# A change to a kernel

A Trainium2 kernel in raw Bass. Each change is traced through the code before it is run; then its result is given, and at the end why.

## The inputs

From the reference program:

~~~python
D_MODEL = 1024
BATCH = 1
SEQ = 256
DEPTH = 2
DEC_BATCH = 1
DEC_SEQ = 256
PAST_LEN = 128
CHUNK = 128
A_GROUPS = 8
A_WIDTH = D_MODEL
A_GROUP_DIM = A_WIDTH // A_GROUPS
B_HEADS = 8
B_HEAD_DIM = D_MODEL // (2 * B_HEADS)
B_WIDTH = B_HEADS * 2 * B_HEAD_DIM
Q_BLOCK = 128
ATTN_SCALE = B_HEAD_DIM ** -0.5
N_BUCKETS = 32
MAX_DIST = 128
D_FF = 2816
CONV_W = 3
EPS = 1e-6
SPLITS = (A_WIDTH, 2 * A_WIDTH, 2 * A_WIDTH + B_WIDTH, 2 * A_WIDTH + 2 * B_WIDTH,
          2 * A_WIDTH + 3 * B_WIDTH, 2 * A_WIDTH + 3 * B_WIDTH + D_MODEL)
IN_COLS = 2 * A_WIDTH + 3 * B_WIDTH + 2 * D_MODEL
kernel_name = "hybrid_sgu_diffattn_encoder"
_drawn_inputs = setup_inputs
def setup_inputs(seed: int = 0) -> dict:
    key = jax.random.key(seed)
    ks = jax.random.split(key, 20)
    f32 = jnp.float32
    nrm = lambda k, shape, scale: jax.random.normal(k, shape, f32) * scale
    return {
        "x_prompt": nrm(ks[0], (BATCH, SEQ, D_MODEL), 1.0),
        "x_sample": nrm(ks[1], (DEC_BATCH, DEC_SEQ, D_MODEL), 1.0),
        "rel_bias": nrm(ks[2], (N_BUCKETS, B_HEADS), 0.5),
        "g_mix": 1.0 + nrm(ks[3], (DEPTH, D_MODEL), 0.02),
        "w_in": nrm(ks[4], (DEPTH, D_MODEL, IN_COLS), D_MODEL ** -0.5),
        "sgu_g": 1.0 + nrm(ks[5], (DEPTH, A_WIDTH), 0.02),
        "sgu_w": nrm(ks[6], (DEPTH, A_GROUPS, CHUNK, CHUNK), 0.5 * CHUNK ** -0.5),
        "sgu_b": 1.0 + nrm(ks[7], (DEPTH, A_GROUPS, CHUNK), 0.1),
        "lam_qk": nrm(ks[8], (DEPTH, 4, B_HEAD_DIM), 0.1),
        "sub_g": 1.0 + nrm(ks[9], (DEPTH, 2 * B_HEAD_DIM), 0.02),
        "w_br": nrm(ks[10], (DEPTH, 2, A_WIDTH, D_MODEL), A_WIDTH ** -0.5),
        "w_out": nrm(ks[11], (DEPTH, D_MODEL, D_MODEL), D_MODEL ** -0.5),
        "g_ffn": 1.0 + nrm(ks[12], (DEPTH, D_MODEL), 0.02),
        "w_up": nrm(ks[13], (DEPTH, D_MODEL, 2 * D_FF), D_MODEL ** -0.5),
        "conv_w": nrm(ks[14], (DEPTH, CONV_W, 2 * D_FF), CONV_W ** -0.5),
        "conv_b": nrm(ks[15], (DEPTH, 2 * D_FF), 0.02),
        "w_down": nrm(ks[16], (DEPTH, D_FF, D_MODEL), D_FF ** -0.5),
        "g_final": 1.0 + nrm(ks[17], (D_MODEL,), 0.02),
    }
def setup_inputs(seed=0):
    import zlib
    import numpy as np
    out = dict(_drawn_inputs(seed))
    spreads = {}
    factors = {'sgu_g': 8.0, 'sub_g': 5.281, 'g_ffn': 3.088, 'conv_b': 2.908, 'g_final': 2.869}
    for name, (base, spread) in spreads.items():
        noise = np.random.default_rng([zlib.crc32(name.encode()), seed]).standard_normal(out[name].shape)
        drawn = base * np.exp(spread * noise) if base else spread * noise
        out[name] = __import__('jax').numpy.asarray(drawn.astype(out[name].dtype))
    for name, factor in factors.items():
        out[name] = (out[name] * factor).astype(out[name].dtype)
    return out
~~~

## The kernel

This version passes the check below. Parts that the changes do not touch are left out, as marked.

~~~python
import math
import numpy as np
import concourse.bass as bass
from concourse import mybir
F32 = mybir.dt.float32
F32R = mybir.dt.float32r
ALU = mybir.AluOpType
ACT = mybir.ActivationFunctionType
AX = mybir.AxisListType
P = 128
D_MODEL = 1024
KT = D_MODEL // P
SEQ = 256
REQS = 2
N = REQS * SEQ
TOK = N // P
DEPTH = 2
HEADS = 8
GROUPS = 8
D_FF = 2816
FT = D_FF // P
CONV_W = 3
EPS = 1e-6
N_BUCKETS = 32
MAX_DIST = 128
ATTN_SCALE = 64 ** -0.5
CW = 256
PAIRS = D_MODEL // CW
FSLOT = D_FF // CW
DCH = [(0, 8), (8, 7), (15, 7)]
COL_U, COL_VA, COL_Q, COL_K, COL_VB, COL_GA, COL_GB = (D_MODEL * i for i in range(7))
S_R = 0
S_U = S_R + 4 * PAIRS
S_M1 = S_U + PAIRS
S_M2 = S_M1 + 2 * PAIRS
S_O = S_M2 + 2 * PAIRS
S_F = S_O + PAIRS
S_D = S_F + 2 * FSLOT
SLOTS = S_D + 3 * PAIRS
HALVES = 2 * SLOTS
EVACS = 2 * S_D + 2 * PAIRS
UNITS = 4 * HEADS
assert SLOTS % 2 == 0
def kd(s):
    s %= SLOTS
    return KD_BESIDE if 4 <= s < S_M1 else KD_FIRST if s < 4 else KD_REST
KD_FIRST, KD_BESIDE, KD_REST = 4, 1, 3
C_CONV = 0
C_NEXT = 4 * 2 * FT
C_FFN = C_NEXT + KT
C_FIRST = C_FFN + KT
C_SUB = C_FIRST + KT
C_ONE = C_SUB + 1
C_LAM = C_ONE + 1
C_SUBS = C_LAM + 1
NPAR = C_SUBS + 1
ROWS2 = C_ONE - P
def lam_init(layer):
    return 0.8 - 0.6 * math.exp(-0.3 * layer)
def bucket_onehot():
    f = np.float32
    half = N_BUCKETS // 2
    exact = half // 2
    rel = np.arange(-(SEQ - 1), SEQ)
    dist = np.abs(rel)
    big = exact + (np.log(np.maximum(dist, 1).astype(f) / f(exact)) / f(math.log(MAX_DIST / exact))
                   * f(half - exact)).astype(np.int32)
    bucket = np.where(rel > 0, half, 0) + np.where(dist < exact, dist, np.minimum(big, half - 1))
    return (bucket[None, :] == np.arange(N_BUCKETS)[:, None]).astype(f)
def encoder_kernel(nc, x_prompt, x_sample, rel_bias, g_mix, w_in, sgu_g, sgu_w, sgu_b, lam_qk, sub_g,
                   w_br, w_out, g_ffn, w_up, conv_w, conv_b, w_down, g_final, y_prompt, y_sample):
    onehot = nc.inline_tensor(bucket_onehot(), "bucket_onehot")
    x_spill = nc.dram_tensor("x_spill", [P, KT, N], F32, kind="Internal")
    bias_rows = nc.dram_tensor("bias_rows", [HEADS, P, 2 * SEQ], F32, kind="Internal")
    KB = 1024
    first_byte = -(-nc.sbuf_base // 64) * 64
    def sb(name, at_kb, shape, dt=F32):
        return nc.alloc_sbuf_tensor_at(name, shape, dt, offset=first_byte + int(at_kb * KB))
# ... lines 79 to 85 left out
    def small(name, shape):
        t = nc.alloc_sbuf_tensor_at(name, shape, F32, offset=first_byte + small_at[0])
        small_at[0] += -(-4 * math.prod(shape[1:]) // 32) * 32
        assert small_at[0] <= 87 * KB
        return t
# ... lines 91 to 96 left out
    eps = small("eps", [P, 1])
    neg_max = [small(f"neg_max{i}", [P, 2]) for i in range(2)]
    exp_sum = [small(f"exp_sum{i}", [P, 2]) for i in range(2)]
    map_wt = [small(f"map_wt{i}", [P, 2]) for i in range(2)]
    va_sq = small("va_sq", [P, TOK, PAIRS])
    va_rms = small("va_rms", [P, TOK])
    conv_par = small("conv_par", [P, 4, 2, 2])
    lam_s = small("lam_s", [P, DEPTH, 2])
    lam_e = small("lam_e", [P, DEPTH, 2])
    va = sb("va", 87, [P, PAIRS, TOK, CW])
    half_m = sb("half_m", 87, [P, KT, N])
    yb_hi = sb("yb_hi", 103, [P, HEADS, N], F32R)
    yb_lo = sb("yb_lo", 119, [P, HEADS, N], F32R)
    m_hi = sb("m_hi", 103, [P, KT, N], F32R)
    m_lo = sb("m_lo", 119, [P, KT, N], F32R)
    q_st = [sb(f"q_st{i}", kb, [P, 2, N], F32R) for i, kb in enumerate((163, 131, 151))]
    k_hi = [sb(f"k_hi{i}", kb, [P, 2, N], F32R) for i, kb in enumerate((195, 135, 155))]
    k_lo = [sb(f"k_lo{i}", kb, [P, 2, N], F32R) for i, kb in enumerate((199, 139, 159))]
    qk_f32 = [sb(f"qk_f32_{i}", 115 + 2 * i, [P, N]) for i in range(2)]
    v_tok = [sb(f"v_tok{i}", 143 + 4 * i, [P, TOK, CW]) for i in range(2)]
    x_res = sb("x_res", 135, [P, KT, N])
    u_t = sb("u_t", 151, [P, KT, N])
    bias_t = sb("bias_t", 167, [P, HEADS, 3 * P])
    logit = [sb(f"logit{i}", 179 + 2 * i, [P, 2, SEQ]) for i in range(2)]
    attn = [sb(f"attn{i}", 183 + i, [P, SEQ]) for i in range(2)]
    attn_t = [sb(f"attn_t{i}", 185 + 2 * i, [P, 2, SEQ]) for i in range(2)]
    head_o = sb("head_o", 189, [P, N])
    head_sq = sb("head_sq", 191, [P, N])
    head_rms = sb("head_rms", 193, [P, N])
    sgu_raw = sb("sgu_raw", 167, [P, GROUPS, P])
    sgu_t = sb("sgu_t", 203, [P, GROUPS, P])
    gain_b = sb("gain_b", 135, [P, D_MODEL])
    sbias_b = sb("sbias_b", 139, [P, GROUPS, P])
# ... lines 130 to 138 left out
    g_hi = sb("g_hi", 87, [P, FT, N], F32R)
    g_lo = sb("g_lo", 151, [P, FT, N], F32R)
    up = [sb(f"up{i}", 131 + 2 * i, [P, REQS, SEQ]) for i in range(2)]
    conv = [sb(f"conv{i}", 195 + 2 * i, [P, REQS, SEQ]) for i in range(2)]
    act = [sb(f"act{i}", 199 + 2 * i, [P, REQS, SEQ]) for i in range(2)]
    gated = [sb(f"gated{i}", 203 + 2 * i, [P, N]) for i in range(2)]
    x_tok = sb("x_tok", 103, [P, TOK, D_MODEL])
    par_rows = sb("par_rows", 151, [P, DEPTH, 2, P])
    lam_in = sb("lam_in", 153, [P, DEPTH, 4, 64])
    lam_pr = sb("lam_pr", 155, [P, DEPTH, 2, 64])
    buckets = sb("buckets", 157, [N_BUCKETS, 2 * SEQ - 1])
    table = sb("table", 159, [N_BUCKETS, HEADS])
    bias_v = sb("bias_v", 187, [HEADS, 2 * SEQ])
    gain_fin = sb("gain_fin", 199, [P, D_MODEL])
    y_tok = sb("y_tok", 151, [P, TOK, D_MODEL])
    bank = [nc.alloc_psum_tensor(f"bank{i}", [P, 512], F32) for i in range(8)]
    PAR_BANK = 4
    LOGIT, TRANS, HEAD = 4, 6, 7
    def f32(ap):
        return ap.bitcast(F32)
    sem = nc.alloc_semaphore
    ident_ok = sem("ident_ok")
    consts = sem("consts")
    raw_in = [sem(f"raw_in{i}") for i in range(2)]
    hi_split = sem("hi_split")
    lo_vector = sem("lo_vector")
    lo_pool = sem("lo_pool")
    proj_done = sem("proj_done")
    evacuated = sem("evacuated")
    xg_hi_ok, xg_lo_ok = sem("xg_hi_ok"), sem("xg_lo_ok")
    sq_ok = sem("sq_ok")
    sum_ok = sem("sum_ok")
    ss_done = sem("ss_done")
    log_ok, rms_ok = sem("log_ok"), sem("rms_ok")
    rms_t, rms_col_ok = sem("rms_t"), sem("rms_col_ok")
    par_ok = sem("par_ok")
    qk_hi_ok = sem("qk_hi_ok")
    qk_lo_vector = sem("qk_lo_vector")
    k_lo_pool = sem("k_lo_pool")
    spilled, reloaded = sem("spilled"), sem("reloaded")
    bias_in, sguw_in, sgu_in = sem("bias_in"), sem("sguw_in"), sem("sgu_in")
    sguw_t, sguw_ok = sem("sguw_t"), sem("sguw_ok")
    qk_done, biased, max_ok, exp_ok = sem("qk_done"), sem("biased"), sem("max_ok"), sem("exp_ok")
    recip_ok, wt_ok, map1_ok, attn_ok = sem("recip_ok"), sem("wt_ok"), sem("map1_ok"), sem("attn_ok")
    trans_done, attn_t_ok, pv_done = sem("trans_done"), sem("attn_t_ok"), sem("pv_done")
    head_o_ok, head_sq_ok, head_ss = sem("head_o_ok"), sem("head_sq_ok"), sem("head_ss")
    head_ln_ok, head_rms_ok, head_y_ok = sem("head_ln_ok"), sem("head_rms_ok"), sem("head_y_ok")
    yb_hi_ok, yb_lo_ok = sem("yb_hi_ok"), sem("yb_lo_ok")
    va_sq_ok, va_sum_ok, va_ln_ok, va_rms_ok = sem("va_sq_ok"), sem("va_sum_ok"), sem("va_ln_ok"), sem("va_rms_ok")
    va_n_ok, mixed, mix_b_ok, mix_y_ok = sem("va_n_ok"), sem("mixed"), sem("mix_b_ok"), sem("mix_y_ok")
    ya_hi_ok, ya_lo_ok = sem("ya_hi_ok"), sem("ya_lo_ok")
    gate_ok, merged_ok, m_hi_ok, m_lo_ok = sem("gate_ok"), sem("merged_ok"), sem("m_hi_ok"), sem("m_lo_ok")
    conv_par_ok, conv1_ok, conv0_ok, conv2_ok = sem("conv_par_ok"), sem("conv1_ok"), sem("conv0_ok"), sem("conv2_ok")
    act_ok, gated_ok, g_hi_ok, g_lo_ok = sem("act_ok"), sem("gated_ok"), sem("g_hi_ok"), sem("g_lo_ok")
# ... lines 193 to 198 left out
    Y_ORDER = range(TOK)
    Y_BANKS = (4, 5, 6, 0, 1)
    PAR_LOADS = 7
    SETUP_EVACS = KT
    def evac_n(l, e):
        return l * EVACS + (SETUP_EVACS + e + 1)
    def slot_evac(s, half):
        return 2 * s + half
    def down_evac(pair, half):
        return 2 * S_D + 2 * pair + half
    def proj_n(l, s, half, off=0):
        return l * HALVES + off + (2 * s + half + 1)
    def units(i):
        return i // 4, (i // 2) % 2, i % 2
# ... lines 213 to 215 left out
    def _(sp):
# ... lines 217 to 219 left out
        with sp.Fori(0, DEPTH) as l:
            def load(s, src, off=0, n=8):
                sp.wait_ge(lo_vector, l * SLOTS + off + (s + 1))
                sp.wait_ge(lo_pool, l * SLOTS + off + (s + 1))
                sp.dma_start(raw[s % 2][:, 0:n, :], src).then_inc(raw_in[s % 2], 16)
            def block_of(w, col, kt=(0, 8)):
                v = w[bass.ds(l, 1)].rearrange("a (t p) c -> p (a t) c", p=P)
                return v[:, kt[0]:kt[0] + kt[1], bass.ds(col, CW)]
# ... lines 228 to 247 left out
            sbias_row = sgu_b[bass.ds(l, 1)].rearrange("a g t -> (a g t)").partition_broadcast(P)
            sp.wait_ge(qk_done, l * UNITS + UNITS)
            sp.dma_start(gain_b[:, :], gain_row)\
              .then_inc(sgu_in, 16)
# ... lines 252 to 267 left out
            with sp.Fori(0, PAIRS // 2) as j:
                for n in range(2):
                    for c, kt in enumerate(DCH):
                        load(S_D + 3 * n + c, block_of(w_down, (2 * j + n) * CW, kt), off=6 * j, n=kt[1])
        sp.wait_ge(lo_vector, DEPTH * SLOTS + 1)
# ... lines 273 to 276 left out
        sp.wait_ge(spilled, 16 * DEPTH)
        for n, t in enumerate(Y_ORDER):
            sp.wait_ge(y_ok[n % 2], n // 2 + 1)
            y = (y_prompt, y_sample)[t // 2]
            sp.dma_start(y[0, (t % 2) * P:(t % 2 + 1) * P, :], y_tok[:, t, :]).then_inc(y_out, 16)
        sp.wait_ge(y_out, 16 * TOK)
    @block.gpsimd
    def _(pool):
        nc.gpsimd.memset(ident[:, :], 0.0).then_inc(ident_ok, 1)
        pool.wait_ge(ident_ok, 1)
        nc.gpsimd.affine_select(out=ident[:, :], in_=ident[:, :], compare_op=ALU.not_equal, fill=1.0, base=0,
                                pattern=[[-1, P]], channel_multiplier=1).then_inc(ident_ok, 1)
        nc.gpsimd.memset(junk[:, :], 0.0).then_inc(lo_pool, 2)
        def add_squares(norm):
            for m in range(1, KT):
                pool.wait_ge(sq_ok, norm * KT + (m + 1))
                if m == 1:
                    nc.gpsimd.tensor_tensor(sq_sum[:, :], sq[0][:, :], sq[1][:, :], ALU.add).then_inc(sum_ok, 1)
                else:
                    pool.wait_ge(sum_ok, norm * (KT - 1) + (m - 1))
                    nc.gpsimd.tensor_tensor(sq_sum[:, :], sq_sum[:, :], sq[m % 2][:, :], ALU.add)\
                      .then_inc(sum_ok, 1)
                yield m
        for m in add_squares(0):
            if m == 1:
                pool.wait_ge(hi_split, 2)
                nc.gpsimd.tensor_tensor(w_lo[0][:, kd(0):, :], raw[0][:, kd(0):, :], f32(w_hi[0][:, kd(0):, :]), ALU.subtract)\
                  .then_inc(lo_pool, 1)
        with pool.Fori(0, DEPTH) as l:
            def split(s, off=0, n=8):
                p_ = s % 2
                pool.wait_ge(hi_split, 2 * (l * SLOTS + off) + 2 * (s + 1))
                nc.gpsimd.tensor_tensor(w_lo[p_][:, kd(s):n, :], raw[p_][:, kd(s):n, :], f32(w_hi[p_][:, kd(s):n, :]),
                                        ALU.subtract).then_inc(lo_pool, 1)
            def k_parts(p, half):
                t, hi, lo = qk_f32[half], k_hi[(2 * p + half) % 3], k_lo[(2 * p + half) % 3]
                pool.wait_ge(qk_hi_ok, l * 16 + 4 * p + (half + 3))
                for m in range(2):
                    rows = slice(64 * m, 64 * m + 64)
                    nc.gpsimd.tensor_tensor(lo[rows, m, :], t[rows, :], f32(hi[rows, m, :]), ALU.subtract)\
                      .then_inc(k_lo_pool, 1)
                    pool.wait_ge(k_lo_pool, l * 16 + 4 * p + (2 * half + m + 1))
            split(1)
            for p in range(PAIRS):
                split(4 * p + 2)
                k_parts(p, 0)
                split(4 * p + 3)
                k_parts(p, 1)
                split(4 * p + 4)
                split(4 * p + 5)
            split(S_U + 2)
            split(S_U + 3)
            with pool.Fori(0, (S_O - S_M1) // 2) as t:
                for n in range(2):
                    split(S_M1 + n, off=2 * t)
            sums = add_squares(2 * l + 1)
            for n in range(PAIRS + 2):
                split(S_O + n)
                for _ in range((0, 0, 1, 2, 2, 2)[n]):
                    next(sums)
            with pool.Fori(1, FSLOT) as i:
                for n in range(2):
                    split(S_F + n, off=2 * i)
# ... lines 340 to 350 left out
    def _(sc):
        def norm_operands(norm, m, ready, scale, first=False):
            sc.wait_ge(evacuated, ready)
            nc.scalar.activation(xg_hi[:, m, :], x_res[:, m, :], ACT.Identity, scale=scale).then_inc(xg_hi_ok, 1)
            if m >= 2:
                sc.wait_ge(sum_ok, norm * (KT - 1) + max(1, m - 2))
            elif not first:
                sc.wait_ge(sum_ok, norm * (KT - 1))
            nc.scalar.activation(sq[m % 2][:, :], x_res[:, m, :], ACT.Square).then_inc(sq_ok, 1)
        def split_slot(l, s, off=0, n=8, free=True):
            sc.wait_ge(raw_in[s % 2], (l * SLOTS + off) * 8 + 16 * (s // 2 + 1))
            if free:
                sc.wait_ge(proj_done, proj_n(l, s - 2, 1, 2 * off))
            nc.scalar.activation(w_hi[s % 2][:, 0:kd(s), :], raw[s % 2][:, 0:kd(s), :], ACT.Copy).then_inc(hi_split, 1)
            nc.scalar.activation(w_hi[s % 2][:, kd(s):n, :], raw[s % 2][:, kd(s):n, :], ACT.Copy).then_inc(hi_split, 1)
        def norm_rms(norm):
            sc.wait_ge(ss_done, norm + 1)
            nc.scalar.activation(ln_buf[:, :], bank[HEAD][:, :], ACT.Ln, scale=1.0 / D_MODEL, bias=eps[:, :])\
              .then_inc(log_ok, 1)
            sc.wait_ge(log_ok, norm + 1)
            nc.scalar.activation(rms[:, :], ln_buf[:, :], ACT.Exp, scale=-0.5).then_inc(rms_ok, 1)
        for l in range(DEPTH):
            cw = conv_w[l].rearrange("j (t p) -> (j t) p", p=P)
            nxt = g_mix[l + 1] if l + 1 < DEPTH else g_final
            rows = [(cw, CONV_W * 2 * FT), (conv_b[l].rearrange("(t p) -> t p", p=P), 2 * FT),
                    (nxt.rearrange("(t p) -> t p", p=P), KT), (g_ffn[l].rearrange("(t p) -> t p", p=P), KT),
                    (g_mix[l].rearrange("(t p) -> t p", p=P), KT), (sub_g[l:l + 1, :], 1)]
            at = 0
            for src, n in rows:
                done = 0
                while done < n:
# ... lines 382 to 397 left out
        nc.scalar.activation(lam_e[:, :, :], lam_s[:, :, :], ACT.Exp).then_inc(lam_e_ok, 1)
        sc.wait_ge(setup_c, 2 * DEPTH + 1)
        nc.scalar.dma_start(bias_rows.ap()[:, :, 0:2 * SEQ - 1],
                            bias_v[:, 0:2 * SEQ - 1].unsqueeze(1).to_broadcast([HEADS, P, 2 * SEQ - 1]))\
          .then_inc(bias_out, 16)
        with sc.Fori(0, DEPTH) as l:
            def split(s, off=0, n=8, free=True):
                split_slot(l, s, off, n, free)
            def qk_hi(p, o):
                h, t = 2 * p + o % 2, qk_f32[o % 2]
                sc.wait_ge(evacuated, evac_n(l, slot_evac(S_R + 4 * p + o // 2, o % 2)))
                if h >= 3:
                    sc.wait_ge(qk_done, l * UNITS + 4 * (h - 2))
                if (p, o) == (0, 3):
                    sc.wait_ge(spilled, l * 16 + 16)
                for m in range(2):
                    rows, other = slice(64 * m, 64 * m + 64), slice(64 - 64 * m, 128 - 64 * m)
                    dst = (q_st if o < 2 else k_hi)[h % 3]
                    last = nc.scalar.activation(dst[rows, m, :], t[rows, :], ACT.Copy)
                    if o >= 2:
                        last = nc.scalar.activation(dst[other, m, :], t[rows, :], ACT.Copy)
                last.then_inc(qk_hi_ok, 1)
            def exps(r, i):
                a = 8 * r + i
                sc.wait_ge(max_ok, l * UNITS + a + 1)
                for m in range(2):
                    nc.scalar.activation(logit[i % 2][:, m, :], logit[i % 2][:, m, :], ACT.Exp,
                                         bias=neg_max[i % 2][:, m:m + 1],
                                         accum_out=exp_sum[i % 2][:, m:m + 1]).then_inc(exp_ok, 1)
            def turned(r, i):
                a, j, (_h, _r, qt) = 8 * r + i, i // 2, units(i)
                sc.wait_ge(trans_done, l * UNITS + a + 1)
                if 4 * r + j >= 2 and qt == 0:
                    sc.wait_ge(pv_done, l * 16 + 4 * r + j - 1)
                nc.scalar.activation(attn_t[j % 2][:, :, qt * P:(qt + 1) * P],
                                     bank[TRANS][:, 0:2 * P].rearrange("p (k q) -> p k q", k=2), ACT.Copy)\
                  .then_inc(attn_t_ok, 1)
            def head_out(h):
                if h:
                    sc.wait_ge(yb_lo_ok, l * HEADS + h)
                sc.wait_ge(pv_done, l * 16 + 2 * h + 2)
                nc.scalar.activation(head_o[:, :], bank[HEAD][:, :], ACT.Copy).then_inc(head_o_ok, 1)
                sc.wait_ge(head_o_ok, l * HEADS + h + 1)
                nc.scalar.activation(head_sq[:, :], head_o[:, :], ACT.Square).then_inc(head_sq_ok, 1)
            def head_norm(h):
                sc.wait_ge(head_ss, l * HEADS + h + 1)
                nc.scalar.activation(head_rms[:, :], bank[HEAD][:, :], ACT.Ln, scale=1.0 / P, bias=eps[:, :])\
                  .then_inc(head_ln_ok, 1)
                sc.wait_ge(head_ln_ok, l * HEADS + h + 1)
                nc.scalar.activation(head_rms[:, :], head_rms[:, :], ACT.Exp, scale=-0.5).then_inc(head_rms_ok, 1)
            def head_hi(h):
                sc.wait_ge(head_y_ok, l * HEADS + h + 1)
                nc.scalar.activation(yb_hi[:, h, :], head_o[:, :], ACT.Copy).then_inc(yb_hi_ok, 1)
            def va_squares(p, half):
                sc.wait_ge(evacuated, evac_n(l, slot_evac(S_R + 4 * p + 3, half)))
                for t in (2 * half, 2 * half + 1):
                    n = 4 * p + t
                    if n:
                        sc.wait_ge(va_sq_ok, l * 16 + n)
                    nc.scalar.activation(junk[:, :], va[:, p, t, :], ACT.Square,
                                         accum_out=va_sq[:, t, p:p + 1]).then_inc(va_sq_ok, 1)
            def attention_window(r, i):
                if r and i < 2:
                    turned(r - 1, 6 + i)
                if i >= 2:
# ... lines 463 to 513 left out
            def sigmoid(s, off, half):
                sc.wait_ge(evacuated, evac_n(l, slot_evac(s, half)) + 2 * off)
                nc.scalar.activation(gate[half][:, :], gate[half][:, :], ACT.Sigmoid).then_inc(gate_ok, 1)
            def gating_hi(j, half):
                sc.wait_ge(mix_y_ok, l * 8 + j * 2 + (half + 1))
                nc.scalar.activation(ya_hi[:, bass.ds(2 * j + half, 1), :].rearrange("p a n -> p (a n)"),
                                     mix[half][:, :], ACT.Copy).then_inc(ya_hi_ok, 1)
            split(S_M1 + 1)
            turned(PAIRS - 1, 6)
# ... lines 523 to 539 left out
            with sc.Fori(0, PAIRS) as j:
# ... lines 541 to 544 left out
                for half in range(2):
                    sc.wait_ge(merged_ok, l * 8 + j * 2 + (half + 1))
                    nc.scalar.activation(m_hi[:, bass.ds(2 * j + half, 1), :].rearrange("p a n -> p (a n)"),
                                         merged[half][:, :], ACT.Copy).then_inc(m_hi_ok, 1)
            for n in range(PAIRS):
                split(S_O + n + 1)
# ... lines 551 to 553 left out
            def conv_centre(ab, i, half):
                sc.wait_ge(evacuated, evac_n(l, slot_evac(S_F + ab, half)) + 4 * i)
                if (ab, half) == (0, 0):
                    sc.wait_ge(conv_par_ok, l * FSLOT + i + 1)
                nc.scalar.activation(conv[half][:, :, :], up[half][:, :, :], ACT.Identity,
                                     bias=conv_par[:, 3, ab, half:half + 1],
                                     scale=conv_par[:, 1, ab, half:half + 1]).then_inc(conv1_ok, 1)
# ... lines 561 to 576 left out
            def gated_hi(i, half):
                sc.wait_ge(gated_ok, (l * FSLOT + i) * 2 + (half + 1))
                nc.scalar.activation(g_hi[:, bass.ds(2 * i + half, 1), :].rearrange("p a n -> p (a n)")
                                     if not isinstance(i, int) else g_hi[:, 2 * i + half, :],
                                     gated[half][:, :], ACT.Copy).then_inc(g_hi_ok, 1)
            mlp(0, first=True)
            with sc.Fori(1, FSLOT) as i:
# ... lines 584 to 599 left out
        for t in Y_ORDER[1::2]:
            nc.scalar.activation(y_tok[:, t, :], y_tok[:, t, :], ACT.Copy, scale=rms_col[:, t:t + 1]).then_inc(y_ok[1], 1)
    @block.vector
    def _(ve):
# ... lines 604 to 606 left out
        def take_parameters(l):
            for b in range(2):
                ve.wait_ge(par_t, 2 * l + b + 1)
                n = P if b == 0 else ROWS2
                nc.vector.tensor_copy(par_all[:, l, b * P:b * P + n], bank[PAR_BANK + 2 * (l % 2) + b][:, 0:n])\
                  .then_inc(setup_c, 1)
        take_parameters(0)
        def split_x(norm, m, ready, gain):
            ve.wait_ge(evacuated, ready)
            ve.wait_ge(xg_hi_ok, norm * KT + (m + 1))
            nc.vector.scalar_tensor_tensor(xg_lo[:, m, :], x_res[:, m, :], gain, f32(xg_hi[:, m, :]),
                                           ALU.mult, ALU.subtract).then_inc(xg_lo_ok, 1)
        def copy_x(m):
            ve.wait_ge(setup_t, m + 1)
            nc.vector.tensor_copy(x_res[:, m, :], bank[m % 4][:, :]).then_inc(evacuated, 1)
        copy_x(0)
        for m in range(KT):
# ... lines 624 to 628 left out
            if m == 1:
                ve.wait_ge(hi_split, 1)
                nc.vector.tensor_tensor(w_lo[0][:, 0:kd(0), :], raw[0][:, 0:kd(0), :], f32(w_hi[0][:, 0:kd(0), :]),
                                        ALU.subtract).then_inc(lo_vector, 1)
        for l in range(1, DEPTH):
            take_parameters(l)
# ... lines 635 to 642 left out
        for l in range(DEPTH):
            nc.vector.tensor_tensor(lam_s[:, l, 0:1], lam_e[:, l, 1:2], lam_e[:, l, 0:1], ALU.subtract)\
              .then_inc(lam_ok, 1)
        ve.wait_ge(lam_ok, DEPTH)
# ... lines 647 to 653 left out
        ve.wait_ge(setup_t, KT + 1)
        nc.vector.tensor_copy(bias_v[:, 0:2 * SEQ - 1], bank[4][0:HEADS, 0:2 * SEQ - 1]).then_inc(setup_c, 1)
        ve.wait_ge(lam_ok, 3 * DEPTH)
        with ve.Fori(0, DEPTH) as l:
            par_of_l = par_all[:, bass.ds(l, 1), :].rearrange("p a c -> p (a c)")
            ve.wait_ge(xg_lo_ok, l * 16 + 8)
            nc.vector.tensor_copy(par[:, :], par_of_l)\
              .then_inc(par_ok, 1)
            def split(s, off=0):
                p_ = s % 2
                ve.wait_ge(hi_split, 2 * (l * SLOTS + off) + (2 * s + 1))
                nc.vector.tensor_tensor(w_lo[p_][:, 0:kd(s), :], raw[p_][:, 0:kd(s), :], f32(w_hi[p_][:, 0:kd(s), :]),
                                        ALU.subtract).then_inc(lo_vector, 1)
            def qk_lo(p, o):
                h, t = 2 * p + o % 2, qk_f32[o % 2]
                hi, lo = ((q_st, q_st) if o < 2 else (k_hi, k_lo))
                ve.wait_ge(qk_hi_ok, l * 16 + 4 * p + (o + 1))
                for m in range(2):
                    rows, other = slice(64 * m, 64 * m + 64), slice(64 - 64 * m, 128 - 64 * m)
                    last = nc.vector.tensor_tensor(lo[h % 3][other, m, :], t[rows, :], f32(hi[h % 3][rows, m, :]),
                                                   ALU.subtract)
                last.then_inc(qk_lo_vector, 1)
            def per_token(ap, t, n):
                return rms_col[:, t:t + 2].unsqueeze(2).to_broadcast([P, 2, n])
            def evac_round(p, n, half):
                s = S_R + 4 * p + n
                b = bank[2 * (s % 2) + half]
                ve.wait_ge(proj_done, proj_n(l, s, half))
                if n < 2:
                    if n == 0 and p == 0 and half == 0:
                        ve.wait_ge(rms_ok, 2 * l + 1)
                    if n or p:
                        ve.wait_ge(qk_lo_vector, l * 16 + 4 * p + (2 * n + half - 1))
                    if n == 0 and p:
                        ve.wait_ge(k_lo_pool, l * 16 + 4 * p + (2 * half - 2))
                    nc.vector.tensor_tensor(qk_f32[half][:, :], b[:, :], rms[:, :], ALU.mult).then_inc(evacuated, 1)
                else:
                    t = 2 * half
                    if n == 2 and p == 0 and half == 0:
                        ve.wait_ge(rms_col_ok, l + 1)
                        ve.wait_ge(spilled, l * 16 + 16)
                    if n == 2 and p >= 2 and half == 0:
                        ve.wait_ge(pv_done, l * 16 + 4 * (p - 1))
                    dst = v_tok[p % 2][:, t:t + 2, :] if n == 2 else va[:, p, t:t + 2, :]
                    nc.vector.tensor_tensor(dst, b[:, :].rearrange("p (t c) -> p t c", t=2),
                                            per_token(rms_col, t, CW), ALU.mult).then_inc(evacuated, 1)
            def softmax_in(r, i):
                a, (hh, _r, qt) = 8 * r + i, units(i)
                if a == 0:
                    ve.wait_ge(bias_in, l * 16 + 16)
                ve.wait_ge(qk_done, l * UNITS + a + 1)
                head = 2 * r + hh
                rel = bias_t[:, head:head + 1, P - qt * P:P - qt * P + SEQ].to_broadcast([P, 2, SEQ])
                nc.vector.scalar_tensor_tensor(
                    logit[i % 2][:, :, :], bank[LOGIT + i % 2][:, :].rearrange("p (m k) -> p m k", m=2),
                    ATTN_SCALE, rel, ALU.mult, ALU.add).then_inc(biased, 1)
                ve.wait_ge(biased, l * UNITS + a + 1)
                nc.vector.tensor_reduce(neg_max[i % 2][:, :], logit[i % 2][:, :, :], AX.X, ALU.max, negate=True)\
                  .then_inc(max_ok, 1)
            def softmax_out(r, i):
                a = 8 * r + i
                ve.wait_ge(exp_ok, l * 2 * UNITS + 2 * a + 2)
                nc.vector.reciprocal(map_wt[i % 2][:, :], exp_sum[i % 2][:, :]).then_inc(recip_ok, 1)
                ve.wait_ge(recip_ok, l * UNITS + a + 1)
                nc.vector.tensor_tensor(map_wt[i % 2][:, :], map_wt[i % 2][:, :], par[:, C_ONE:C_LAM + 1], ALU.mult)\
                  .then_inc(wt_ok, 1)
                ve.wait_ge(wt_ok, l * UNITS + a + 1)
                if a >= 2:
                    ve.wait_ge(trans_done, l * UNITS + a - 1)
                nc.vector.tensor_scalar(attn[i % 2][:, :], logit[i % 2][:, 1, :], map_wt[i % 2][:, 1:2], None,
                                        ALU.mult).then_inc(map1_ok, 1)
                ve.wait_ge(map1_ok, l * UNITS + a + 1)
                nc.vector.scalar_tensor_tensor(attn[i % 2][:, :], logit[i % 2][:, 0, :], map_wt[i % 2][:, 0:1],
                                               attn[i % 2][:, :], ALU.mult, ALU.add).then_inc(attn_ok, 1)
            def head_y_(h):
                if h:
                    ve.wait_ge(yb_lo_ok, l * HEADS + h)
                ve.wait_ge(head_rms_ok, l * HEADS + h + 1)
                nc.vector.scalar_tensor_tensor(head_o[:, :], head_o[:, :], par[:, C_SUBS:C_SUBS + 1],
                                               head_rms[:, :], ALU.mult, ALU.mult).then_inc(head_y_ok, 1)
            def head_lo(h):
                ve.wait_ge(yb_hi_ok, l * HEADS + h + 1)
                nc.vector.tensor_tensor(yb_lo[:, h, :], head_o[:, :], f32(yb_hi[:, h, :]), ALU.subtract)\
                  .then_inc(yb_lo_ok, 1)
            ve.wait_ge(par_ok, l + 1)
# ... lines 739 to 781 left out
                def tile(t, half):
                    return t[:, bass.ds(2 * j + half, 1), :].rearrange("p a n -> p (a n)")
# ... lines 784 to 823 left out
                def tile(t, half):
                    return t[:, bass.ds(2 * j + half, 1), :].rearrange("p a n -> p (a n)")
# ... lines 826 to 853 left out
            def mlp(i):
# ... lines 855 to 859 left out
                def count(ab, half):
                    return (l * FSLOT + i) * 4 + 2 * ab + half + 1
                def evacuate(ab, half):
                    if ab:
                        ve.wait_ge(conv2_ok, count(ab, half) - 2)
                    ve.wait_ge(proj_done, proj_n(l, S_F + ab, half, 4 * i))
                    nc.vector.tensor_tensor(up[half][:, :, :].rearrange("p r n -> p (r n)"), bank[2 * ab + half][:, :],
                                            rms[:, :], ALU.mult).then_inc(evacuated, 1)
                def convolve(ab, half):
                    c, u, k = conv[half], up[half], count(ab, half)
                    ve.wait_ge(conv1_ok, k)
                    nc.vector.scalar_tensor_tensor(c[:, :, 1:SEQ], u[:, :, 0:SEQ - 1], conv_par[:, 0, ab, half:half + 1],
                                                   c[:, :, 1:SEQ], ALU.mult, ALU.add).then_inc(conv0_ok, 1)
                    ve.wait_ge(conv0_ok, k)
                    nc.vector.scalar_tensor_tensor(c[:, :, 0:SEQ - 1], u[:, :, 1:SEQ], conv_par[:, 2, ab, half:half + 1],
                                                   c[:, :, 0:SEQ - 1], ALU.mult, ALU.add).then_inc(conv2_ok, 1)
                    if ab:
                        ve.wait_ge(conv2_ok, k)
# ... lines 878 to 897 left out
            def gated_lo(i, half):
                def tile(t):
                    return t[:, 2 * i + half, :] if isinstance(i, int) else \
                        t[:, bass.ds(2 * i + half, 1), :].rearrange("p a n -> p (a n)")
                ve.wait_ge(g_hi_ok, (l * FSLOT + i) * 2 + (half + 1))
                nc.vector.tensor_tensor(tile(g_lo), gated[half][:, :], f32(tile(g_hi)), ALU.subtract)\
                  .then_inc(g_lo_ok, 1)
# ... lines 905 to 931 left out
    def _(pe):
        pe.wait_ge(ident_ok, 2)
        pe.wait_ge(consts, 2)
        def turn_parameters(l):
            pe.wait_ge(par_in[l], 16 * PAR_LOADS)
            for b in range(2):
                n = P if b == 0 else ROWS2
                nc.tensor.transpose(bank[PAR_BANK + 2 * (l % 2) + b][:, 0:n], par_rows[0:n, l, b, :], ident[0:n, 0:n])\
                  .then_inc(par_t, 1)
        turn_parameters(0)
        pe.wait_ge(x_in, 32)
        for m in range(KT):
            if m >= 4:
                pe.wait_ge(evacuated, m - 3)
            for t in range(TOK):
                last = nc.tensor.transpose(bank[m % 4][:, t * P:(t + 1) * P], x_tok[:, t, m * P:(m + 1) * P], ident[:, :])
            last.then_inc(setup_t, 1)
        for l in range(1, DEPTH):
            if l >= 2:
# ... lines 951 to 956 left out
        with pe.Fori(0, DEPTH) as l:
            def split_ready(s, off=0):
                pe.wait_ge(lo_vector, l * SLOTS + off + (s + 3))
            def split_ready_rest(s, off=0):
                pe.wait_ge(lo_pool, l * SLOTS + off + (s + 3))
            def product(out, s, half, x_hi, x_lo, kt, k0=0, first=True, last=True, before_k=None, k_pool=None):
                cols, w = slice(half * P, (half + 1) * P), s % 2
                for k in range(kt):
                    if k == kd(s) and k_pool is not None:
                        k_pool()
                    if before_k is not None:
                        before_k(k)
                    a = k0 + k
                    nc.tensor.matmul(out, w_hi[w][:, k, cols], x_hi[:, a, :], start=first and k == 0, stop=False)
                    nc.tensor.matmul(out, w_hi[w][:, k, cols], x_lo[:, a, :], start=False, stop=False)
                    mm = nc.tensor.matmul(out, w_lo[w][:, k, cols], x_hi[:, a, :], start=False,
                                          stop=last and k == kt - 1)
                return mm
            def bank_free(s, half, off=0):
                if s >= 2:
                    pe.wait_ge(evacuated, evac_n(l, slot_evac(s - 2, half)) + 2 * off)
                else:
                    pe.wait_ge(evacuated, evac_n(l, 2 * s + half - 4))
            def feature_half(s, half, x_hi, x_lo, off=0, before_k=None):
                w = s % 2
                if half == 0:
                    split_ready(s, off)
                bank_free(s, half, off)
                product(bank[2 * w + half][:, :], s, half, x_hi, x_lo, KT, before_k=before_k,
                        k_pool=(lambda: split_ready_rest(s, off)) if half == 0 else None).then_inc(proj_done, 1)
            def token_half(s, half):
                w = s % 2
# ... lines 989 to 991 left out
                for a in range(2):
                    t = slice((2 * half + a) * P, (2 * half + a + 1) * P)
                    out = bank[2 * w + half][:, a * CW:(a + 1) * CW]
                    for k in range(KT):
                        if k == kd(s) and half == 0 and a == 0:
                            split_ready_rest(s)
                        nc.tensor.matmul(out, xg_hi[:, k, t], w_hi[w][:, k, :], start=k == 0, stop=False)
                        nc.tensor.matmul(out, xg_lo[:, k, t], w_hi[w][:, k, :], start=False, stop=False)
                        mm = nc.tensor.matmul(out, xg_hi[:, k, t], w_lo[w][:, k, :], start=False, stop=k == KT - 1)
                mm.then_inc(proj_done, 1)
            def sum_partitions(norm):
                pe.wait_ge(sum_ok, (norm + 1) * (KT - 1))
                nc.tensor.matmul(bank[HEAD][:, :], ones[:, :], sq_sum[:, :], start=True, stop=True).then_inc(ss_done, 1)
            def logits(r, i):
                a, (hh, req, qt) = 8 * r + i, units(i)
                h = (2 * r + hh) % 3
                if i == 0:
                    pe.wait_ge(qk_lo_vector, l * 16 + 4 * r + 4)
                    pe.wait_ge(k_lo_pool, l * 16 + 4 * r + 4)
                    if r == 0:
                        pe.wait_ge(sguw_ok, l * 2 + 2)
                if a >= 2:
                    pe.wait_ge(biased, l * UNITS + a - 1)
                q0 = req * SEQ + qt * P
                for m in range(2):
                    for k_part in (k_hi, k_lo):
                        mm = nc.tensor.matmul(bank[LOGIT + i % 2][:, m * SEQ:(m + 1) * SEQ], q_st[h][:, m, q0:q0 + P],
                                              k_part[h][:, m, req * SEQ:(req + 1) * SEQ],
                                              start=k_part is k_hi, stop=k_part is k_lo)
                mm.then_inc(qk_done, 1)
            def turn(r, i):
                a = 8 * r + i
                pe.wait_ge(attn_ok, l * UNITS + a + 1)
                if a:
                    pe.wait_ge(attn_t_ok, l * UNITS + a)
                for kt in range(2):
                    mm = nc.tensor.transpose(bank[TRANS][:, kt * P:(kt + 1) * P], attn[i % 2][:, kt * P:(kt + 1) * P],
                                             ident[:, :])
                mm.then_inc(trans_done, 1)
            def values(r, j):
                hh, req, st, n = j // 2, j % 2, r % 2, 4 * r + j
                pe.wait_ge(attn_t_ok, l * UNITS + 2 * n + 2)
                if j == 0:
                    pe.wait_ge(evacuated, evac_n(l, slot_evac(S_R + 4 * r + 2, 1)))
                if req == 0 and n:
                    pe.wait_ge(head_ln_ok, l * HEADS + n // 2)
                for kt in range(2):
                    mm = nc.tensor.matmul(bank[HEAD][:, req * SEQ:(req + 1) * SEQ],
                                          v_tok[st][:, 2 * req + kt, hh * P:(hh + 1) * P], attn_t[j % 2][:, kt, :],
                                          start=kt == 0, stop=kt == 1)
                mm.then_inc(pv_done, 1)
            def head_sum(h):
                pe.wait_ge(head_sq_ok, l * HEADS + h + 1)
                nc.tensor.matmul(bank[HEAD][:, :], ones[:, :], head_sq[:, :], start=True, stop=True).then_inc(head_ss, 1)
            def x_ready(norm):
                return lambda k: pe.wait_ge(xg_lo_ok, norm * KT + (k + 1))
            for n in range(4):
                for half in range(2):
                    if n < 2:
                        feature_half(S_R + n, half, xg_hi, xg_lo,
                                     before_k=x_ready(2 * l) if n + half == 0 else None)
                    else:
                        token_half(S_R + n, half)
                    if n == 0 and half == 1:
                        pe.wait_ge(par_ok, l + 1)
                        sum_partitions(2 * l)
                    if n == 1 and half == 0:
                        pe.wait_ge(rms_ok, 2 * l + 1)
                        for t in range(TOK):
                            mm = nc.tensor.transpose(bank[HEAD][:, t * P:(t + 1) * P], rms[:, t * P:(t + 1) * P], ident[:, :])
                        mm.then_inc(rms_t, 1)
                    if n == 2 and half == 0:
                        pe.wait_ge(sguw_in, l * 16 + 16)
                        for g in range(GROUPS):
                            mm = nc.tensor.transpose(bank[LOGIT + g // 4][:, (g % 4) * P:(g % 4 + 1) * P], sgu_raw[:, g, :],
                                                     ident[:, :])
                            if g % 4 == 3:
                                mm.then_inc(sguw_t, 1)
            pe.wait_ge(rms_col_ok, l + 1)
            logits(0, 0)
# ... lines 1072 to 1096 left out
            def mixing(j):
                pe.wait_ge(va_n_ok, l * 16 + 4 * j + 4)
                for half in range(2):
                    for n in range(TOK):
                        mm = nc.tensor.matmul(bank[LOGIT + half][:, n * P:(n + 1) * P], va_n[:, n, half * P:(half + 1) * P],
                                              sgu_t[:, bass.ds(2 * j + half, 1), :].rearrange("p a t -> p (a t)"),
                                              start=True, stop=True)
                    mm.then_inc(mixed, 1)
            feature_half(S_M1, 0, xg_hi, xg_lo)
            turn(PAIRS - 1, 7)
# ... lines 1107 to 1125 left out
            for half in range(2):
                feature_half(S_O, half, m_hi, m_lo,
                             before_k=(lambda k: pe.wait_ge(m_lo_ok, l * 8 + (k + 1))) if half == 0 else None)
            for half in range(2):
                feature_half(S_O + 1, half, m_hi, m_lo)
# ... lines 1131 to 1158 left out
        for m in range(KT):
            if m == 6:
                pe.wait_ge(sum_ok, (2 * DEPTH + 1) * (KT - 1))
                for t in range(TOK):
                    mm = nc.tensor.matmul(bank[HEAD][:, t * P:(t + 1) * P], sq_sum[:, t * P:(t + 1) * P], ones[:, :],
                                          start=True, stop=True)
                mm.then_inc(ss_done, 1)
            pe.wait_ge(evacuated, SETUP_EVACS + (DEPTH - 1) * EVACS + down_evac(m // 2, m % 2) + 1)
            if m >= 5:
                pe.wait_ge(y_tok_ok, m - 4)
            for t in range(TOK):
                mm = nc.tensor.transpose(bank[Y_BANKS[m % 5]][:, t * P:(t + 1) * P], x_res[:, m, t * P:(t + 1) * P],
                                         ident[:, :])
            mm.then_inc(y_t, 1)
    block.__exit__(None, None, None)
_INS = ["x_prompt", "x_sample", "rel_bias", "g_mix", "w_in", "sgu_g", "sgu_w", "sgu_b", "lam_qk", "sub_g",
        "w_br", "w_out", "g_ffn", "w_up", "conv_w", "conv_b", "w_down", "g_final"]
_OUTS = [((1, SEQ, D_MODEL), "float32"), ((1, SEQ, D_MODEL), "float32")]
def kernel(**inputs):
# ... lines 1178 to 1181 left out
    for name in _INS:
        a = np.ascontiguousarray(inputs[name])
        arrays[f"in_{name}"] = a
        args.append(nc.dram_tensor(f"in_{name}", a.shape, mybir.dt.from_np(a.dtype), kind="ExternalInput").ap())
    for i, (shape, dtype) in enumerate(_OUTS):
        args.append(nc.dram_tensor(f"out_{i}", shape, mybir.dt.from_np(np.dtype(dtype)), kind="ExternalOutput").ap())
# ... lines 1188 to 1191 left out
~~~

## The check

Each version is built for the chip and then run in the instruction-level simulator with its race detector on. The run must end, and the outputs must be finite and agree with the reference within bounds. A version can fail by a data race, a semaphore race, a deadlock, NaN or inf, wrong values, a read of memory that it has not written, or a refusal by the build. The simulator fills memory that was never written with NaN and refuses most reads of bytes that still belong to an earlier tile.

## Change 1, to the kernel above

~~~diff
--- before.py
+++ after.py
@@ -109,9 +109,10 @@
     yb_lo = sb("yb_lo", 119, [P, HEADS, N], F32R)
     m_hi = sb("m_hi", 103, [P, KT, N], F32R)
     m_lo = sb("m_lo", 119, [P, KT, N], F32R)
-    q_st = [sb(f"q_st{i}", kb, [P, 2, N], F32R) for i, kb in enumerate((163, 131, 151))]
-    k_hi = [sb(f"k_hi{i}", kb, [P, 2, N], F32R) for i, kb in enumerate((195, 135, 155))]
-    k_lo = [sb(f"k_lo{i}", kb, [P, 2, N], F32R) for i, kb in enumerate((199, 139, 159))]
+    q_hi = [sb(f"q_hi{i}", kb, [P, N], F32R) for i, kb in enumerate((163, 131, 151))]
+    q_lo = [sb(f"q_lo{i}", kb, [P, N], F32R) for i, kb in enumerate((165, 133, 153))]
+    k_hi = [sb(f"k_hi{i}", kb, [P, N], F32R) for i, kb in enumerate((195, 135, 155))]
+    k_lo = [sb(f"k_lo{i}", kb, [P, N], F32R) for i, kb in enumerate((197, 137, 157))]
     qk_f32 = [sb(f"qk_f32_{i}", 115 + 2 * i, [P, N]) for i in range(2)]
     v_tok = [sb(f"v_tok{i}", 143 + 4 * i, [P, TOK, CW]) for i in range(2)]
     x_res = sb("x_res", 135, [P, KT, N])
@@ -151,7 +152,10 @@
     bias_v = sb("bias_v", 187, [HEADS, 2 * SEQ])
     gain_fin = sb("gain_fin", 199, [P, D_MODEL])
     y_tok = sb("y_tok", 151, [P, TOK, D_MODEL])
-    bank = [nc.alloc_psum_tensor(f"bank{i}", [P, 512], F32) for i in range(8)]
+    bank = [nc.alloc_psum_tensor(f"bank{i}", [P, 512], F32) for i in range(4)]
+    map_banks = nc.alloc_psum_tensor("map_banks", [P, 2, 512], F32)
+    bank += [map_banks[:, m, :] for m in range(2)]
+    bank += [nc.alloc_psum_tensor(f"bank{i}", [P, 512], F32) for i in (6, 7)]
     PAR_BANK = 4
     LOGIT, TRANS, HEAD = 4, 6, 7
     def f32(ap):
@@ -174,7 +178,6 @@
     par_ok = sem("par_ok")
     qk_hi_ok = sem("qk_hi_ok")
     qk_lo_vector = sem("qk_lo_vector")
-    k_lo_pool = sem("k_lo_pool")
     spilled, reloaded = sem("spilled"), sem("reloaded")
     bias_in, sguw_in, sgu_in = sem("bias_in"), sem("sguw_in"), sem("sgu_in")
     sguw_t, sguw_ok = sem("sguw_t"), sem("sguw_ok")
@@ -308,20 +311,10 @@
                 pool.wait_ge(hi_split, 2 * (l * SLOTS + off) + 2 * (s + 1))
                 nc.gpsimd.tensor_tensor(w_lo[p_][:, kd(s):n, :], raw[p_][:, kd(s):n, :], f32(w_hi[p_][:, kd(s):n, :]),
                                         ALU.subtract).then_inc(lo_pool, 1)
-            def k_parts(p, half):
-                t, hi, lo = qk_f32[half], k_hi[(2 * p + half) % 3], k_lo[(2 * p + half) % 3]
-                pool.wait_ge(qk_hi_ok, l * 16 + 4 * p + (half + 3))
-                for m in range(2):
-                    rows = slice(64 * m, 64 * m + 64)
-                    nc.gpsimd.tensor_tensor(lo[rows, m, :], t[rows, :], f32(hi[rows, m, :]), ALU.subtract)\
-                      .then_inc(k_lo_pool, 1)
-                    pool.wait_ge(k_lo_pool, l * 16 + 4 * p + (2 * half + m + 1))
             split(1)
             for p in range(PAIRS):
                 split(4 * p + 2)
-                k_parts(p, 0)
                 split(4 * p + 3)
-                k_parts(p, 1)
                 split(4 * p + 4)
                 split(4 * p + 5)
             split(S_U + 2)
@@ -410,13 +403,8 @@
                     sc.wait_ge(qk_done, l * UNITS + 4 * (h - 2))
                 if (p, o) == (0, 3):
                     sc.wait_ge(spilled, l * 16 + 16)
-                for m in range(2):
-                    rows, other = slice(64 * m, 64 * m + 64), slice(64 - 64 * m, 128 - 64 * m)
-                    dst = (q_st if o < 2 else k_hi)[h % 3]
-                    last = nc.scalar.activation(dst[rows, m, :], t[rows, :], ACT.Copy)
-                    if o >= 2:
-                        last = nc.scalar.activation(dst[other, m, :], t[rows, :], ACT.Copy)
-                last.then_inc(qk_hi_ok, 1)
+                dst = (q_hi if o < 2 else k_hi)[h % 3]
+                nc.scalar.activation(dst[:, :], t[:, :], ACT.Copy).then_inc(qk_hi_ok, 1)
             def exps(r, i):
                 a = 8 * r + i
                 sc.wait_ge(max_ok, l * UNITS + a + 1)
@@ -666,13 +654,10 @@
                                         ALU.subtract).then_inc(lo_vector, 1)
             def qk_lo(p, o):
                 h, t = 2 * p + o % 2, qk_f32[o % 2]
-                hi, lo = ((q_st, q_st) if o < 2 else (k_hi, k_lo))
+                hi, lo = ((q_hi, q_lo) if o < 2 else (k_hi, k_lo))
                 ve.wait_ge(qk_hi_ok, l * 16 + 4 * p + (o + 1))
-                for m in range(2):
-                    rows, other = slice(64 * m, 64 * m + 64), slice(64 - 64 * m, 128 - 64 * m)
-                    last = nc.vector.tensor_tensor(lo[h % 3][other, m, :], t[rows, :], f32(hi[h % 3][rows, m, :]),
-                                                   ALU.subtract)
-                last.then_inc(qk_lo_vector, 1)
+                nc.vector.tensor_tensor(lo[h % 3][:, :], t[:, :], f32(hi[h % 3][:, :]), ALU.subtract)\
+                  .then_inc(qk_lo_vector, 1)
             def per_token(ap, t, n):
                 return rms_col[:, t:t + 2].unsqueeze(2).to_broadcast([P, 2, n])
             def evac_round(p, n, half):
@@ -684,8 +669,6 @@
                         ve.wait_ge(rms_ok, 2 * l + 1)
                     if n or p:
                         ve.wait_ge(qk_lo_vector, l * 16 + 4 * p + (2 * n + half - 1))
-                    if n == 0 and p:
-                        ve.wait_ge(k_lo_pool, l * 16 + 4 * p + (2 * half - 2))
                     nc.vector.tensor_tensor(qk_f32[half][:, :], b[:, :], rms[:, :], ALU.mult).then_inc(evacuated, 1)
                 else:
                     t = 2 * half
@@ -705,7 +688,7 @@
                 head = 2 * r + hh
                 rel = bias_t[:, head:head + 1, P - qt * P:P - qt * P + SEQ].to_broadcast([P, 2, SEQ])
                 nc.vector.scalar_tensor_tensor(
-                    logit[i % 2][:, :, :], bank[LOGIT + i % 2][:, :].rearrange("p (m k) -> p m k", m=2),
+                    logit[i % 2][:, :, :], map_banks[:, :, 0:SEQ],
                     ATTN_SCALE, rel, ALU.mult, ALU.add).then_inc(biased, 1)
                 ve.wait_ge(biased, l * UNITS + a + 1)
                 nc.vector.tensor_reduce(neg_max[i % 2][:, :], logit[i % 2][:, :, :], AX.X, ALU.max, negate=True)\
@@ -1007,17 +990,17 @@
                 h = (2 * r + hh) % 3
                 if i == 0:
                     pe.wait_ge(qk_lo_vector, l * 16 + 4 * r + 4)
-                    pe.wait_ge(k_lo_pool, l * 16 + 4 * r + 4)
                     if r == 0:
                         pe.wait_ge(sguw_ok, l * 2 + 2)
-                if a >= 2:
-                    pe.wait_ge(biased, l * UNITS + a - 1)
+                if a:
+                    pe.wait_ge(biased, l * UNITS + a)
                 q0 = req * SEQ + qt * P
-                for m in range(2):
-                    for k_part in (k_hi, k_lo):
-                        mm = nc.tensor.matmul(bank[LOGIT + i % 2][:, m * SEQ:(m + 1) * SEQ], q_st[h][:, m, q0:q0 + P],
-                                              k_part[h][:, m, req * SEQ:(req + 1) * SEQ],
-                                              start=k_part is k_hi, stop=k_part is k_lo)
+                for n, (q_part, k_part) in enumerate(((q_hi, k_hi), (q_lo, k_hi), (q_hi, k_lo))):
+                    for m in range(2):
+                        rows = slice(64 * m, 64 * m + 64)
+                        mm = nc.tensor.matmul(map_banks[:, m, 0:SEQ],
+                                              q_part[h][rows, q0:q0 + P], k_part[h][rows, req * SEQ:(req + 1) * SEQ],
+                                              start=n == 0, stop=n == 2)
                 mm.then_inc(qk_done, 1)
             def turn(r, i):
                 a = 8 * r + i
~~~

### Trace

1. The hunks, in order.
- SBUF: `q_st`, `k_hi`, `k_lo` of shape [P,2,N] become `q_hi`, `q_lo`, `k_hi`, `k_lo` of shape [P,N], F32R, 2 KiB each, three slots.
- PSUM: banks 4 and 5 become one tensor `map_banks` [P,2,512]; `bank[4]` and `bank[5]` are its slices.
- Semaphore `k_lo_pool` is removed.
- GpSimd: `k_parts` and its calls are removed.
- ScalarE `qk_hi`: one Copy over 128 partitions, increments `qk_hi_ok`.
- VectorE `qk_lo`: one subtract over 128 partitions, increments `qk_lo_vector`.
- `evac_round`: the `k_lo_pool` wait is removed.
- `softmax_in`: reads `map_banks[:, :, 0:SEQ]`.
- `logits`: the `k_lo_pool` wait is removed, the `biased` wait goes from `a - 1` to `a`, and six K=64 matmuls write banks 4 and 5.

2. SBUF layout. 512 x 4 B = 2 KiB per tensor.
- Slot 0: q_hi 163-165, q_lo 165-167, k_hi 195-197, k_lo 197-199.
- Slot 1: 131-133, 133-135, 135-137, 137-139.
- Slot 2: 151-153, 153-155, 155-157, 157-159.

The old ranges were q 163-167, 131-135, 151-155 and k_hi 195-199, 135-139, 155-159. Each new q pair lies in the old `q_st` range and each new k pair in the old `k_hi` range. The new tensors do not overlap each other, and no new bytes are touched.

3. Does `k_lo` meet another tenant at its new address? Slot 1 `k_lo` at 137-139 lies inside `x_res` (135-151), which is spilled. It is first written by `qk_lo(0,3)` with h=1, after `qk_hi_ok >= l*16+4`. That increment comes from `qk_hi(0,3)`, which holds `sc.wait_ge(spilled, l * 16 + 16)`, so the spill read precedes the write. `gain_b` (135-139) is loaded after `sp.wait_ge(qk_done, l * UNITS + UNITS)`, which follows every logits read. For slots 0 and 2, each `k_lo` write follows the `qk_hi` of the same (p,o) through `qk_hi_ok`. That `qk_hi` formerly wrote these same bytes as part of `k_hi`, so the write inherits its waits.

4. Slot reuse. `qk_hi` waits `qk_done >= l*32 + 4*(h-2)` for h>=3. For h=3 this is 4, units 0-3 of head 0, which used slot 0. For h=5 it is 12, head 2. For h=7 it is 20, head 4 in slot 1. `qk_done` is attached to the last of the six matmuls, and the Trainium skill page "TensorE: Matmul & The Clock Gate" states that matmuls start and end in program order. The increment therefore covers all six reads. The `lo` writes follow through `qk_hi_ok`.

5. Who writes before the first read? `logits(r,0)` waits `qk_lo_vector >= l*16 + 4r + 4`: 4 for r=0, 16 for r=3, 20 for l=1, r=0. There is one increment per (p,o), so four per pair. Each `qk_lo` waited on its `qk_hi`, and each instruction writes the whole [128,512] tensor. All four names of both heads are complete by then.

6. The removed GpSimd block.
- The `k_lo_pool` wait in `evac_round` protected `qk_f32` from the GpSimd reader, which is gone. The remaining readers are `qk_hi` and `qk_lo`. The wait `qk_lo_vector >= l*16 + 4p + 2n + half - 1` gives 1 for (p=0,n=1,half=0), the q reader of buffer 0; 3 for (1,0,0), the k reader of buffer 0; 14 for (3,1,1), which is `qk_lo(3,1)`. These cover both readers.
- GpSimd also loses its waits on `qk_hi_ok`. Its `split` keeps `hi_split`, and the ScalarE `split_slot` waits `proj_done` for slot s-2 before it increments that, so the write of `w_lo` stays ordered after the TensorE reads.
- The diff removes five places naming `k_lo_pool`, and no printed line still uses it.

7. Values. Formerly `q_st[:, m]` stacked hi and lo, `k_hi` held hi twice and `k_lo` held lo twice, giving four terms. Now for map m, rows 64m..64m+63 give qh·kh + ql·kh + qh·kl. The dropped lo·lo term is second order, and `product` uses the same three-term form. The output is [128 queries, 256 keys], and `logit[:, m, :]` receives bank 4+m, so the map index is kept.

8. PSUM accumulation. Issue order is (n0,m0), (n0,m1), (n1,m0) and so on. `start=n == 0` fires once per bank per unit. The Trainium skill page "PSUM — Partial Sum Buffer" says a first matmul clears written-bits only in the bank holding its output, so the start in bank 5 leaves the open group in bank 4 intact. It also says different row tiles must not write one bank at once. Here m=0 (rows 0-63) writes only bank 4 and m=1 (rows 64-127) only bank 5. `lhsT` and `rhs` start on the same partition, 0 or 64, and the output starts at partition 0.

9. Is the bank free when a unit starts? Both banks are now single-buffered. `pe.wait_ge(biased, l * UNITS + a)` gives 1 for a=1, 16 for a=16, 31 for a=31, each the read of unit a-1. For a=0, `sguw_ok >= l*2+2` covers the copies of the transposed `sgu_raw` out of banks 4 and 5. VectorE reads after `qk_done >= a+1`, and the next TensorE write waits for that read, so the two engines never share the banks. At a=8, do half-array matmuls meet full-array writes in these banks? Projections go to banks 0-3, `turn` to 6, `values` to 7.

10. After the last unit, `mixing` writes `bank[LOGIT + half]`. Formerly unit 31 read bank 5 and unit 30 read bank 4; now unit 31 reads both. `mixing` waits on `va_n_ok`. The printed code places `turn(PAIRS - 1, 7)` right after `feature_half(S_M1, 0, ...)`, and that waits `attn_ok >= 32`, which follows `biased` 32. Where `mixing(0)` is called is left out. Bank 5 needed the same ordering against unit 31 before the change, through the single `va_n_ok` wait ahead of both halves.

11. Does the tighter wait close a cycle? `logits(a)` now needs `softmax_in(a-1)`, which needs `qk_done >= a` from `logits(a-1)`, already issued. A hang arises only if VectorE places, at or ahead of `softmax_in(a-1)`, a wait that depends, directly or through other engines, on TensorE work issued after `logits(a)`. The interleaving in `attention_window` and in the matching VectorE and TensorE loops is left out. The printed lines give no such cycle.

12. Legality. The `softmax_in` read has dim 0 on partitions, a step of 512 elements, then 256 contiguous: two banks in one instruction. The Trainium skill page "Advanced Engine Details and Errata" allows a multi-bank PSUM read on trn2. It has one PSUM input. `qk_lo` now has both SBUF inputs starting at partition 0. `map_banks` takes 4 KiB after four whole banks, so the total stays at eight banks. The slices are indexed again as `bank[4][0:HEADS, ...]`, which is ordinary slicing of an access pattern. On float32r operands in a 64-row tile, the Trainium skill does not say.

13. Weighing. No printed line gives a race, an unwritten read or a wrong sum. The riskiest new access is the TensorE write into the single-buffered `map_banks` against the VectorE read of the previous unit, closed by `pe.wait_ge(biased, l * UNITS + a)`. The open risks, in order, are a cycle through the left-out interleaving (step 11), a build refusal of the 64-row float32r matmuls (step 12), and a conflict between row tiles. None is shown by the code. The version is expected to pass.

Verdict before the run: it passes the check (chance of passing: 66 in 100).

### Result

The version passed the check. It also gave the right result on a Trainium2 chip.

## Why change 1 passed

A near version failed with a data race:

~~~text
PsumBankConflict: PSUM bank conflict (core 0): DVE READ(map_banks) and the earlier PE WRITE(map_banks) both use PSUM bank 4, partitions 0-31, and nothing orders them: the earlier instruction is PE instruction #349 and engine DVE is only synchronized with PE instructions through #344.
Prior Instruction I-4542 :  PE Matmult out=[dt.float32@map_banks_set+256:[[1024, 128], [1, 256]]] in=[dt.float32r@k_lo0_91_set:[[512, 64], [1, 256]], dt.float32r@q_hi0_82_set+128:[[512, 64], [1, 128]]] start_tensor_calc=False stop_tensor_calc=True tile_size=(64, 128) tile_position=(0, 0) 
[cut]
~~~

From that version to this one:

~~~diff
--- before.py
+++ after.py
@@ -689,5 +689,5 @@
                 rel = bias_t[:, head:head + 1, P - qt * P:P - qt * P + SEQ].to_broadcast([P, 2, SEQ])
                 nc.vector.scalar_tensor_tensor(
-                    logit[i % 2][:, :, :], map_banks[:, :, (i % 2) * SEQ:(i % 2 + 1) * SEQ],
+                    logit[i % 2][:, :, :], map_banks[:, :, 0:SEQ],
                     ATTN_SCALE, rel, ALU.mult, ALU.add).then_inc(biased, 1)
                 ve.wait_ge(biased, l * UNITS + a + 1)
@@ -993,11 +993,11 @@
                     if r == 0:
                         pe.wait_ge(sguw_ok, l * 2 + 2)
-                if a >= 2:
-                    pe.wait_ge(biased, l * UNITS + a - 1)
+                if a:
+                    pe.wait_ge(biased, l * UNITS + a)
                 q0 = req * SEQ + qt * P
                 for n, (q_part, k_part) in enumerate(((q_hi, k_hi), (q_lo, k_hi), (q_hi, k_lo))):
                     for m in range(2):
                         rows = slice(64 * m, 64 * m + 64)
-                        mm = nc.tensor.matmul(map_banks[:, m, (i % 2) * SEQ:(i % 2 + 1) * SEQ],
+                        mm = nc.tensor.matmul(map_banks[:, m, 0:SEQ],
                                               q_part[h][rows, q0:q0 + P], k_part[h][rows, req * SEQ:(req + 1) * SEQ],
                                               start=n == 0, stop=n == 2)
~~~

The weak place is the hand-over of `map_banks` between TensorE and VectorE. Each unit now writes bank 4 (m=0) and bank 5 (m=1), and `softmax_in` reads both in one instruction. `pe.wait_ge(biased, l * UNITS + a)` holds unit a until unit a-1 has been read, and `ve.wait_ge(qk_done, l * UNITS + a + 1)` holds the read until all six matmuls finish.

The deciding rule stands on the page that step 8 cites: two engines must not use one bank and quadrant at once, even on disjoint columns.

The near version alternated columns with `(i % 2) * SEQ` and kept `if a >= 2` with `a - 1`, so unit 1 started with no `biased` wait. The message fits this. `I-4542` writes at `+256`, reads `k_lo0` at no offset and `q_hi0` at `+128`, and has the stop flag and tile (0, 0): likely unit 1, n=2, m=0, the fifth matmul. #349 is five past #344, so #344 likely ends unit 0 and the reader is `softmax_in(0, 0)`.

In the kernel before the change the same `a - 1` wait was safe, because `bank[LOGIT + i % 2]` put neighbouring units in different banks. The tighter wait is what orders the pair; alternating columns together with it is not run.

The trace in hindsight. Step 9 decided it, and step 13 named the same wait; `biased` values 1, 16 and 31 recount correctly, as do 4, 12, 20 in step 4 and 1, 3, 14 in step 6.

Resting on left-out lines: step 6 (`split_slot` waits on `proj_done` only `if free`, and not all callers are printed), step 9 (what increments `sguw_ok`), step 10 (where `mixing(0)` is called) and step 11 (the interleaving).

The result settles the open doubts for the runs made: no cycle, the build accepts 64-row float32r matmuls, and the row tiles and three-term logits gave the right result on the chip.

To carry over. When a change moves matmul outputs between PSUM banks, list the banks each trip writes and reads, and recompute the producer's wait by bank. A wait two trips back is enough only if neighbouring trips use different banks or different quadrants of a bank; different columns of one bank do not separate TensorE from VectorE.
